# A change to a kernel

A Trainium2 kernel in Tile for eight cores. Each change is traced through the code before it is run; then its result is given, and at the end why.

## The inputs

From the reference program:

~~~python
D_MODEL = 1024
BATCH = 1
SEQ = 512
DEPTH = 1
N_META = 16
BLOCK_Q = 128
RMS_EPS = 1e-6
MLA_HEADS = 16
MLA_Q_RANK = 256
MLA_KV_RANK = 128
MLA_NOPE_DIM = 64
MLA_ROPE_DIM = 32
MLA_V_DIM = 64
MLA_WIDTH = MLA_HEADS * MLA_V_DIM
MLA_SCALE = 1.0 / math.sqrt(MLA_NOPE_DIM + MLA_ROPE_DIM)
ROPE_THETA = 10000.0
FOX_HEADS = 16
FOX_HEAD_DIM = 64
FOX_WIDTH = FOX_HEADS * FOX_HEAD_DIM
FOX_SCALE = 1.0 / math.sqrt(FOX_HEAD_DIM)
IN_SPLITS = (MLA_Q_RANK, MLA_KV_RANK, MLA_ROPE_DIM, MLA_WIDTH,
             FOX_WIDTH, FOX_WIDTH, FOX_WIDTH, FOX_HEADS, FOX_WIDTH,
             D_MODEL, D_MODEL)
IN_WIDTH = sum(IN_SPLITS)
kernel_name = 'hybrid_mla_fox_gated_merge'
_drawn_inputs = setup_float32
def setup_float32(seed: int = 0) -> dict:
    key = jax.random.key(0)
    ks = jax.random.split(key, 13)
    f32 = jnp.float32
    def gain(k, n):
        return 1.0 + 0.1 * jax.random.normal(k, (DEPTH, n), f32)
    def dense(k, fan_in, fan_out):
        return jax.random.normal(k, (DEPTH, fan_in, fan_out), f32) * fan_in ** -0.5
    return {
        'x': jax.random.normal(ks[0], (BATCH, SEQ, D_MODEL), f32),
        'meta_tokens': jax.random.normal(ks[1], (N_META, D_MODEL), f32),
        'pre_norm_g': gain(ks[2], D_MODEL),
        'w_in': dense(ks[3], D_MODEL, IN_WIDTH),
        'fox_forget_b': jax.random.uniform(ks[4], (DEPTH, FOX_HEADS), f32, 1.0, 4.0),
        'mla_q_norm_g': gain(ks[5], MLA_Q_RANK),
        'mla_kv_norm_g': gain(ks[6], MLA_KV_RANK),
        'w_uq': dense(ks[7], MLA_Q_RANK, MLA_HEADS * (MLA_NOPE_DIM + MLA_ROPE_DIM)),
        'w_ukv': dense(ks[8], MLA_KV_RANK, MLA_HEADS * (MLA_NOPE_DIM + MLA_V_DIM)),
        'w_br_mla': dense(ks[9], MLA_WIDTH, D_MODEL),
        'w_br_fox': dense(ks[10], FOX_WIDTH, D_MODEL),
        'w_out': dense(ks[11], D_MODEL, D_MODEL),
        'post_norm_g': gain(ks[12], D_MODEL),
    }
def setup_float32(seed=0):
    import zlib
    import numpy as np
    out = dict(_drawn_inputs(seed))
    spreads = {}
    factors = {}
    for name, (base, spread) in spreads.items():
        noise = np.random.default_rng([zlib.crc32(name.encode()), seed]).standard_normal(out[name].shape)
        drawn = base * np.exp(spread * noise) if base else spread * noise
        out[name] = __import__('jax').numpy.asarray(drawn.astype(out[name].dtype))
    for name, factor in factors.items():
        out[name] = (out[name] * factor).astype(out[name].dtype)
    return out
def setup_inputs():
    return {k: jnp.asarray(v).astype(jnp.bfloat16) for k, v in setup_float32(0).items()}
~~~

## The kernel

This version passes the check below. Parts that the changes do not touch are left out, as marked.

~~~python
import math
import ml_dtypes
import numpy as np
from concourse import bass, mybir
BF = mybir.dt.bfloat16
F32 = mybir.dt.float32
ACT = mybir.ActivationFunctionType
ALU = mybir.AluOpType
AX = mybir.AxisListType
D = 1024
NM = 16
S = 512
L = S + NM
EPS = 1e-6
MLA_SCALE = 1.0 / math.sqrt(96.0)
FOX_SCALE = 0.125
O_LAT, O_ZM, O_FQ, O_FK, O_FV, O_F, O_ZF, O_G = 0, 416, 1440, 2464, 3488, 4512, 4528, 5552
G8 = [list(range(8))]
# ... lines 19 to 26 left out
def _rope_tables():
    half = 16
    inv = 10000.0 ** (-np.arange(half, dtype=np.float64) / half)
    ang = np.arange(L, dtype=np.float64)[:, None] * inv[None, :]
    c, s = np.cos(ang), np.sin(ang)
    ktab = np.concatenate([c, c, -s, s], axis=1).astype(np.float32)
    cq = np.concatenate([c.T, c.T], 0)[:, NM:]
    sq = np.concatenate([-s.T, s.T], 0)[:, NM:]
    qtab = np.concatenate([cq, sq, cq, sq], 0).astype(ml_dtypes.bfloat16)
    return ktab, qtab
def kernel(tc, ins, outs):
    nc = tc.nc
    PE, DVE, SC, GP, SP = nc.tensor, nc.vector, nc.scalar, nc.gpsimd, nc.sync
    out = outs[0]
    x, meta, w_in = ins["x"], ins["meta_tokens"], ins["w_in"]
# ... lines 42 to 44 left out
    with tc.block(schedule_with_timeline_sim=True):
        with (
            tc.sbuf_pool(name="sb", bufs=1) as sb,
            tc.sbuf_pool(name="wk", bufs=2) as wk,
            tc.psum_pool(name="ps", bufs=2) as ps,
        ):
            def T(shape, dt, name):
                return sb.tile(shape, dt, name=name)
            def pbf(name, tag):
                return ps.tile([128, 1024], BF, name=name, tag=tag, bufs=2)
            def pf(name, tag):
                return ps.tile([128, 512], F32, name=name, tag=tag, bufs=2)
            def behind(ins, other):
                tc.add_manual_dep(ins.ins, other.ins.name,
                                  mybir.DependencyInfo(mybir.DependencyClass.NoSync, mybir.DependencyReason.DATA),
                                  reason="issue order")
            def after(ins, other):
                tc.add_manual_dep(ins.ins, other.ins.name,
# ... lines 63 to 66 left out
            for b in range(4):
                SP.dma_start(out=xb[b][:], in_=x[0, 128 * b:128 * (b + 1), :])
                if b == 1:
                    SP.dma_start(out=gl[0:8, :], in_=ins["pre_norm_g"][0, :].rearrange("(k p) -> k p", p=128))
# ... lines 71 to 78 left out
            SP.dma_start(out=gl[8:10, :], in_=ins["mla_q_norm_g"][0, :].rearrange("(k p) -> k p", p=128))
            SP.dma_start(out=gl[10:11, :], in_=ins["mla_kv_norm_g"][:, :])
            ktab = T([80, 64], F32, "ktab")
            SP.dma_start(out=ktab[64:80, :], in_=ktab_d[0:NM, :])
            SP.dma_start(out=ktab[0:64, :], in_=ktab_d[bass.ds(pid * 64 + NM, 64), :])
            fb = T([128, 2], BF, "fb")
            SP.dma_start(out=fb[:], in_=ins["fox_forget_b"][0:1, :].broadcast_to([128, 2]))
# ... lines 86 to 91 left out
            wfk, _ = wload("wfk", O_FK, 128)
            wfq, _ = wload("wfq", O_FQ, 128)
            wuq_r = T([128, 2, 192], BF, "wuq_r")
            SP.dma_start(out=wuq_r[:], in_=ins["w_uq"][0].rearrange("(k p) n -> p k n", p=128))
            wukv = T([128, 2, 128], BF, "wukv")
            for w in range(2):
                SP.dma_start(out=wukv[:, w, :].rearrange("p (h c) -> p h c", h=2),
                             in_=ins["w_ukv"][0].rearrange("p (h w c) -> p h w c", h=2, w=2)[:, :, w, :])
            qtab = T([128, S], BF, "qtab")
            SP.dma_start(out=qtab[:], in_=qtab_d[:, :])
            held = []
            wz = T([128, 8, 256], BF, "wz")
            held.append(SP.dma_start(out=wz[:, :, 128:256], in_=w_v[:, :, bass.ds(pid * 128 + O_ZF, 128)]))
            held.append(SP.dma_start(out=wz[:, :, 0:128], in_=w_v[:, :, bass.ds(pid * 128 + O_ZM, 128)]))
            wg, d = wload("wg", O_G, 256)
            held.append(d)
            wbr = {}
            for nm in ("w_br_mla", "w_br_fox", "w_out"):
                wbr[nm] = T([128, 8, D], BF, nm)
                v = ins[nm][0].rearrange("(k p) n -> p k n", p=128)
                for h in range(4):
                    held.append(SP.dma_start(out=wbr[nm][:, 2 * h:2 * h + 2, :], in_=v[:, 2 * h:2 * h + 2, :]))
            wout = wbr["w_out"]
            gbc = T([128, 512], BF, "gbc")
            xr = T([128, 512], BF, "xr")
            for h in range(2):
                held.append(SP.dma_start(out=gbc[64 * h:64 * h + 64, :],
                            in_=ins["post_norm_g"][0:1, 512 * h:512 * h + 512].broadcast_to([64, 512])))
# ... lines 120 to 123 left out
            SC.preload_act_table_set("natural_log_exp_and_others")
            ident = T([128, 128], BF, "ident")
            DVE.memset(ident[:], 1.0)
            GP.affine_select(out=ident[:], in_=ident[:], pattern=[[1, 128]], compare_op=ALU.is_equal, fill=0.0,
                             base=0, channel_multiplier=-1)
            W = T([128, 384], F32, "W")
            DVE.memset(W[:], 1.0)
            GP.affine_select(out=W[:], in_=W[:], pattern=[[1, 384]], compare_op=ALU.is_equal, fill=0.0,
                             base=-128, channel_multiplier=-1)
# ... lines 133 to 136 left out
            gp = pbf("gp", "mm")
            PE.transpose(gp[:, 0:8], gl[0:8, :], ident[0:8, 0:8])
            DVE.tensor_copy(out=gT[:, 0:8], in_=gp[:, 0:8])
            def power(name, src, n, c):
                t = T([128, c], F32, name + "l")
                SC.activation(out=t[0:n, :], in_=src, func=ACT.Ln)
                r = T([128, c], F32, name)
                SC.activation(out=r[0:n, :], in_=t[0:n, :], func=ACT.Exp, scale=-0.5)
                return r
            uT = T([128, 8, L], BF, "uT")
            uo = T([128, 8, 80], BF, "uo")
            for pr in range(2):
                for hf in range(2):
                    tp = pbf(f"tp{pr}{hf}", "w" if pr == 0 else "s")
                    for kk in range(4):
                        k = 4 * hf + kk
                        for b in range(2):
                            PE.transpose(tp[:, 256 * kk + 128 * b:256 * kk + 128 * b + 128],
                                         xb[2 * pr + b][:, 128 * k:128 * k + 128], ident[:])
                    c0 = NM + 256 * pr
                    for kk in range(4):
                        k = 4 * hf + kk
                        if kk < 2 or (kk == 2 and hf == 0):
                            lastD = DVE.tensor_scalar(out=uT[:, k, c0:c0 + 256], in0=tp[:, 256 * kk:256 * kk + 256],
                                              scalar1=gT[:, k:k + 1], scalar2=None, op0=ALU.mult)
                        else:
                            lastA = SC.activation(out=uT[:, k, c0:c0 + 256], in_=tp[:, 256 * kk:256 * kk + 256], func=ACT.Copy,
                                          scale=gT[:, k:k + 1])
            tp = pbf("tpo", "mm")
            for k in range(8):
                PE.transpose(tp[:, 80 * k:80 * k + 80], xo[0:80, 128 * k:128 * k + 128], ident[0:80, 0:80])
            lastD = DVE.tensor_tensor(out=uo[:], in0=tp[:, 0:640].rearrange("p (k t) -> p k t", k=8),
                              in1=gT[:, 0:8].unsqueeze(2).to_broadcast([128, 8, 80]), op=ALU.mult)
            GP.tensor_copy(out=uT[:, :, 0:NM], in_=uo[:, :, 64:80])
            sqa = T([128, D], BF, "sqa")
            sqd = T([128, D], BF, "sqd")
            for b, src, n in ((1, xb[0], 128), (2, xb[1], 128), (6, xo, 80), (3, xb[2], 128), (4, xb[3], 128)):
                if b in (1, 6, 3):
                    d = SC.activation(out=sqa[0:n, :], in_=src[0:n, :], func=ACT.Square, accum_out=ss[0:n, b:b + 1])
                    if b == 3:
                        behind(d, lastA)
                else:
                    d = DVE.scalar_tensor_tensor(out=sqd[0:n, :], in0=src[0:n, :], scalar=1.0, in1=src[0:n, :],
                                                 op0=ALU.mult, op1=ALU.mult, accum_out=ss[0:n, b:b + 1])
                    behind(d, lastD)
            mcol = T([128, 7], F32, "mcol")
            DVE.tensor_scalar(out=mcol[:], in0=ss[:], scalar1=1.0 / D, scalar2=EPS, op0=ALU.mult, op1=ALU.add)
# ... lines 184 to 186 left out
            rcol = r5[:, 1:5]
            mo = T([80, 2], F32, "mo")
            meps = T([80, 1], F32, "meps")
            DVE.tensor_scalar(out=meps[:], in0=mcol[0:80, 6:7], scalar1=EPS, scalar2=None, op0=ALU.mult)
            tri = T([128, L], BF, "tri")
            DVE.memset(tri[:].bitcast(F32), ONES2)
            GP.affine_select(out=tri[:], in_=tri[:], pattern=[[1, L]], compare_op=ALU.is_ge, fill=0.0,
                             base=0, channel_multiplier=-1)
            pair = T([128, 2, 64], F32, "pair")
            DVE.tensor_tensor(out=pair[:], in0=W[:, 128:192].unsqueeze(1).to_broadcast([128, 2, 64]),
                              in1=W[:, 192:256].unsqueeze(1).to_broadcast([128, 2, 64]), op=ALU.add)
            epst = T([128, 1], F32, "epst")
            DVE.memset(epst[:], EPS)
            KF = [T([128, L], BF, f"KF{h}") for h in range(2)]
            QF = [T([128, S], BF, f"QF{h}") for h in range(2)]
            KM = [T([128, L], BF, f"KM{h}") for h in range(2)]
            QM = [T([128, S], BF, f"QM{h}") for h in range(2)]
            VF = T([128, 5, 2, 65], BF, "VF")
            VM = T([128, 5, 2, 65], BF, "VM")
            LF = T([128, 5, 65], BF, "LF")
            PT = {(br, h): T([128, 6 * S], BF, f"P{br}{h}") for br in "fm" for h in range(2)}
            P = {k: t[:, 0:5 * S].rearrange("p (k c) -> p k c", k=5) for k, t in PT.items()}
            own0 = [(0, 64), (64, 128)]
            aug = [(64, 128), (0, 64)]
            for h in range(2):
                a, b = aug[h]
                DVE.memset(KF[h][a:b, :].bitcast(F32), ONES2)
                DVE.memset(QF[h][a:b, :], 0.0)
            DVE.memset(VF[:, :, :, 64:65], 2.0)
            DVE.memset(VM[:, :, :, 64:65], 2.0)
            DVE.memset(LF[:], 0.0)
            lat = pf("lat", "o")
            for k in range(8):
                PE.matmul(lat[0:80, 0:416], lhsT=uo[:, k, :], rhs=wlat[:, k, :], start=k == 0, stop=k == 7)
            lsq = wk.tile([128, 256], BF, name="lsq", tag="lsq", bufs=1)
            sq_ = T([80, 2], F32, "lss")
            SC.activation(out=lsq[0:80, :], in_=lat[0:80, 0:256], func=ACT.Square, accum_out=sq_[:, 0:1])
            SC.activation(out=lsq[0:80, 0:128], in_=lat[0:80, 256:384], func=ACT.Square, accum_out=sq_[:, 1:2])
            for j, n in ((0, 256), (1, 128)):
                DVE.scalar_tensor_tensor(out=mo[:, j:j + 1], in0=sq_[:, j:j + 1], scalar=1.0 / n, in1=meps[:],
                                         op0=ALU.mult, op1=ALU.add)
            ro = power("ro", mo[:], 80, 2)
            ln = T([80, 512], BF, "ln")
            DVE.tensor_scalar(out=ln[:, 0:256], in0=lat[0:80, 0:256], scalar1=ro[0:80, 0:1], scalar2=None, op0=ALU.mult)
            DVE.tensor_scalar(out=ln[:, 256:384], in0=lat[0:80, 256:384], scalar1=ro[0:80, 1:2], scalar2=None, op0=ALU.mult)
            kt1 = T([80, 32], F32, "kt1")
            kt2 = T([80, 32], F32, "kt2")
            DVE.scalar_tensor_tensor(out=kt1[:], in0=lat[0:80, 384:416], scalar=r5[0:80, 6:7], in1=ktab[:, 0:32], op0=ALU.mult,
                                     op1=ALU.mult)
            DVE.scalar_tensor_tensor(out=kt2[:, 0:16], in0=lat[0:80, 400:416], scalar=r5[0:80, 6:7], in1=ktab[:, 32:48], op0=ALU.mult,
                                     op1=ALU.mult)
            DVE.scalar_tensor_tensor(out=kt2[:, 16:32], in0=lat[0:80, 384:400], scalar=r5[0:80, 6:7], in1=ktab[:, 48:64], op0=ALU.mult,
                                     op1=ALU.mult)
            DVE.tensor_tensor(out=ln[:, 384:512].rearrange("p (r c) -> p r c", r=4),
                              in0=kt1[:].unsqueeze(1).to_broadcast([80, 4, 32]),
                              in1=kt2[:].unsqueeze(1).to_broadcast([80, 4, 32]), op=ALU.add)
            gp2 = pbf("gp2", "mm")
            PE.transpose(gp2[:, 0:11], gl[:], ident[0:11, 0:11])
            DVE.tensor_copy(out=gT[:, 8:11], in_=gp2[:, 8:11])
            tpl = pbf("tpl", "mm")
            for c in range(4):
                PE.transpose(tpl[:, 80 * c:80 * c + 80], ln[:, 128 * c:128 * c + 128], ident[0:80, 0:80])
            lat_tx = T([128, 4, 64], BF, "lat_tx")
            lat_m = T([128, 4, NM], BF, "lat_m")
            tv = tpl[:, 0:320].rearrange("p (c t) -> p c t", c=4)
            DVE.tensor_tensor(out=lat_tx[:, 0:3, :], in0=tv[:, 0:3, 0:64],
                              in1=gT[:, 8:11].unsqueeze(2).to_broadcast([128, 3, 64]), op=ALU.mult)
            lt = DVE.tensor_copy(out=lat_tx[:, 3, :], in_=tv[:, 3, 0:64])
            for d in held[0:3]:
                after(d, lt)
            DVE.tensor_tensor(out=lat_m[:, 0:3, :], in0=tv[:, 0:3, 64:80],
                              in1=gT[:, 8:11].unsqueeze(2).to_broadcast([128, 3, NM]), op=ALU.mult)
            DVE.tensor_copy(out=lat_m[:, 3, :], in_=tv[:, 3, 64:80])
            lat_rx = T([128, 8, 256], BF, "lat_rx")
            with tc.collective(replica_groups=G8, shared_outs=[lat_rx[:]], sems=1, stream="lat") as cc:
                (rs_,) = cc.sems
                inc = cc.remote_dma_broadcast_einops(lat_rx[:], lat_tx[:].rearrange("p c t -> p (c t)"), remote_sem=rs_,
                                                     repeat="R p f -> S p R f")
                cc.wait_inc(rs_, inc, acquire=[lat_rx[:]])
            lrx = lat_rx[:].rearrange("p r (c t) -> p r c t", c=4)
            R = T([128, L], F32, "R")
            rps0 = pf("rps0", "s")
            rps1 = pf("rps1", "o")
            for b in range(4):
                PE.matmul(rps0[:, 128 * b:128 * b + 128], lhsT=r5[:, b + 1:b + 2].to_broadcast([128, 128]), rhs=identf,
                          start=True, stop=True)
            PE.matmul(rps1[:, 0:NM], lhsT=r5[0:80, 6:7].to_broadcast([80, 128]), rhs=W[0:80, 192:208], start=True,
                      stop=True)
            PE.matmul(rps1[:, 64:69], lhsT=W[:, 112:240], rhs=r5[:, 1:6], start=True, stop=False)
            PE.matmul(rps1[:, 64:69], lhsT=W[:, 240:368], rhs=r5[:, 0:5], start=False, stop=False)
            PE.matmul(rps1[:, 64:65], lhsT=W[0:80, 192:320], rhs=r5[0:80, 6:7], start=False, stop=True)
            rp = T([128, 5], F32, "rp")
            DVE.tensor_copy(out=rp[:], in_=rps1[:, 64:69])
            DVE.tensor_copy(out=R[:, 0:NM], in_=rps1[:, 0:NM])
            SC.copy(out=R[:, NM:L], in_=rps0[:])
            rhalf = T([128, 4], F32, "rhalf")
            DVE.tensor_scalar(out=rhalf[:], in0=rcol[:], scalar1=0.5, scalar2=None, op0=ALU.mult)
            fl = T([128, 5, 2], F32, "fl")
            DVE.memset(fl[:, 4, :], 0.0)
            for g in range(2):
                vps = pf(f"vps{g}", "mm")
                kts = (0, 1, 2) if g == 0 else (3, 4)
                for j, kt in enumerate(kts):
                    n = 128 if kt < 4 else 16
                    for k in range(8):
                        PE.matmul(vps[0:n, 130 * j:130 * j + 130], lhsT=uT[:, k, 128 * kt:128 * kt + n], rhs=wfv[:, k, :],
                                  start=k == 0, stop=k == 7)
                for j, kt in enumerate(kts):
                    n = 128 if kt < 4 else 16
                    vv = vps[0:n, 130 * j:130 * j + 128].rearrange("p (h c) -> p h c", h=2)
                    DVE.scalar_tensor_tensor(out=fl[0:n, kt, :], in0=vps[0:n, 130 * j + 128:130 * j + 130],
                                             scalar=rp[0:n, kt:kt + 1], in1=fb[0:n, :], op0=ALU.mult, op1=ALU.add)
                    SC.activation(out=VF[0:n, kt, :, 0:64], in_=vv, func=ACT.Copy, scale=rp[0:n, kt:kt + 1])
            wuq = T([128, 2, 2, 128], BF, "wuq")
            for dst, src, h in (((0, 64), 0, 0), ((64, 96), 64, 0), ((96, 112), 80, 0), ((112, 128), 64, 0),
# ... lines 302 to 307 stand in the diff
            for h in range(2):
# ... lines 309 to 353 stand in the diff
            SC.activation(out=ab[:], in_=ab[:], func=ACT.Exp, scale=-1.0)
            SC.activation(out=ab[:], in_=ab[:], func=ACT.Ln, bias=1.0)
            lf = T([128, 10], F32, "lf")
            DVE.scalar_tensor_tensor(out=lf[:], in0=flf, scalar=0.0, in1=ab[:], op0=ALU.min, op1=ALU.subtract)
            lfv = lf[:].rearrange("p (a b) -> p a b", b=2)
            lh = T([128, 5, 4], BF, "lh")
            DVE.tensor_copy(out=lh[:, :, 0:2], in_=lfv)
# ... lines 361 to 416 stand in the diff
                DVE.reciprocal(out=rs[:], in_=sums[:, idx, :])
                DVE.tensor_tensor(out=rs[:], in0=rs[:], in1=rcol[:], op=ALU.mult)
                on = wk.tile([128, 4, 64], F32, name=f"on{br}{h}", tag="on", bufs=2)
                DVE.tensor_tensor(out=on[:], in0=ov[:, :, 0:64], in1=rs[:].unsqueeze(2).to_broadcast([128, 4, 64]),
                                  op=ALU.mult)
                DVE.tensor_tensor(out=og[br][:, :, 64 * h:64 * h + 64], in0=on[:],
                                  in1=szt[:, :, zoff + 64 * h:zoff + 64 * h + 64], op=ALU.mult)
# ... lines 424 to 482 stand in the diff
            u2 = T([128, 8, 64], F32, "u2")
            mT = T([128, 8, 64], BF, "mT")
            for br, w, off, u in (("m", wbr["w_br_mla"], 0, u1), ("f", wbr["w_br_fox"], 8, u2)):
                for hf in range(2):
                    yv = ybranch(br, w, hf)
                    a, b = 4 * hf, 4 * hf + 4
                    DVE.scalar_tensor_tensor(out=u[:, a:b, :], in0=grx[:, off + a:off + b, :], scalar=1.0, in1=yv,
                                             op0=ALU.add, op1=ALU.mult)
                    if br == "f":
                        DVE.tensor_tensor(out=mT[:, a:b, :], in0=u1[:, a:b, :], in1=u2[:, a:b, :], op=ALU.add)
# ... lines 493 to 499 stand in the diff
            SC.activation(out=sqx[:], in_=xp[:], func=ACT.Square, scale=0.5, accum_out=fss[:])
# ... lines 501 to 507 stand in the diff
            SC.activation(out=rr[:], in_=rl[:], func=ACT.Exp, scale=-0.5)
            ftx = T([128, 512], BF, "ftx")
            frx = [T([128, 8, 256], BF, f"frx{q}") for q in range(2)]
            for q in range(2):
                c = slice(256 * q, 256 * q + 256)
                DVE.scalar_tensor_tensor(out=ftx[:, c], in0=mg[:, c], scalar=rr[:], in1=xr[:, c], op0=ALU.mult,
                                         op1=ALU.add)
                with tc.collective(replica_groups=G8, shared_outs=[frx[q][:]], sems=1, stream=f"fin{q}") as cc:
                    (rs_,) = cc.sems
                    inc = cc.remote_dma_broadcast_einops(frx[q][:], ftx[:, c], remote_sem=rs_, repeat="R p f -> S p R f")
                    cc.wait_inc(rs_, inc, acquire=[frx[q][:]])
                for h in range(2):
                    c0 = 512 * h + 256 * q
                    SP.dma_start(out=out[0, :, c0:c0 + 256].rearrange("(r t) c -> t r c", t=64),
                                 in_=frx[q][64 * h:64 * h + 64, :, :])
~~~

## The check

Each version is built for the chip and then run in the instruction-level simulator with its race detector on. The run must end, and the outputs must be finite and agree with the reference within bounds. A version can fail by a data race, a semaphore race, a deadlock, NaN or inf, wrong values, a read of memory that it has not written, or a refusal by the build. The simulator fills memory that was never written with NaN and refuses most reads of bytes that still belong to an earlier tile. Tile gives a tile its slot at its first write; tiles of one tag take their slots in the order in which the code first writes them, while other ready work may be reordered; a deadlock over slots is found when the kernel is built.

## Change 1, to the kernel above

~~~diff
--- before.py
+++ after.py
@@ -302,6 +302,13 @@
                                 ((0, 32), 160, 1), ((32, 48), 176, 1), ((48, 64), 160, 1), ((64, 128), 96, 1)):
                 n = dst[1] - dst[0]
                 GP.tensor_copy(out=wuq[:, :, h, dst[0]:dst[1]], in_=wuq_r[:, :, src:src + n])
+            last = [None]
+            def chain(ins):
+                if last[0] is not None:
+                    behind(ins, last[0])
+                last[0] = ins
+            def M(*a, **k):
+                chain(PE.matmul(*a, **k))
             ckv = T([128, L], BF, "ckv")
             GP.tensor_copy(out=ckv[:, 0:NM], in_=lat_m[:, 2, :])
             DVE.tensor_copy(out=ckv[:, NM:L].rearrange("p (r t) -> p r t", r=8), in_=lrx[:, :, 2, :])
@@ -309,45 +316,6 @@
                 a, b = aug[h]
                 GP.tensor_copy(out=KM[h][a:b, 0:NM], in_=lat_m[a:b, 3, :])
                 GP.tensor_copy(out=KM[h][a:b, NM:L].rearrange("p (r t) -> p r t", r=8), in_=lrx[a:b, :, 3, :])
-            knp = pf("knp", "mm")
-            knm = pf("knm", "mm")
-            wk_n = wukv[:, 0, :]
-            PE.matmul(knp[:], lhsT=wk_n, rhs=ckv[:, NM:L], start=True, stop=True)
-            PE.matmul(knm[:, 0:NM], lhsT=wk_n, rhs=ckv[:, 0:NM], start=True, stop=True)
-            for h in range(2):
-                a, b = own0[h]
-                DVE.tensor_copy(out=KM[h][a:b, NM:L], in_=knp[a:b, :])
-                DVE.tensor_copy(out=KM[h][a:b, 0:NM], in_=knm[a:b, 0:NM])
-            for h in range(2):
-                qp = pf(f"qp{h}", "mm")
-                for c in range(2):
-                    PE.matmul(qp[:], lhsT=wuq[:, c, h, :], rhs=lrx[:, :, c, :], start=c == 0, stop=c == 1)
-                a, b = own0[h]
-                SC.copy(out=QM[h][a:b, :], in_=qp[a:b, :])
-                a, b = aug[h]
-                DVE.tensor_tensor(out=QM[h][a:b, :], in0=qp[a:b, :], in1=qtab[a:b, :], op=ALU.mult)
-            vmp = pf("vmp", "mm")
-            vmt = pf("vmt", "mm")
-            for kt in range(5):
-                n = 128 if kt < 4 else 16
-                dst = vmp[:, 128 * kt:128 * kt + 128] if kt < 4 else vmt[0:n, 0:128]
-                PE.matmul(dst, lhsT=ckv[:, 128 * kt:128 * kt + n], rhs=wukv[:, 1, :], start=True, stop=True)
-            DVE.tensor_copy(out=VM[:, 0:4, :, 0:64], in_=vmp[:].rearrange("p (k h c) -> p k h c", k=4, h=2))
-            DVE.tensor_copy(out=VM[0:16, 4, :, 0:64], in_=vmt[0:16, 0:128].rearrange("p (h c) -> p h c", h=2))
-            kps = pf("kps", "w")
-            kpm = pf("kpm", "s")
-            for k in range(8):
-                PE.matmul(kps[:], lhsT=wfk[:, k, :], rhs=uT[:, k, NM:L], start=k == 0, stop=k == 7)
-            for k in range(8):
-                PE.matmul(kpm[:, 0:NM], lhsT=wfk[:, k, :], rhs=uT[:, k, 0:NM], start=k == 0, stop=k == 7)
-            qps = pf("qps", "w")
-            for k in range(8):
-                PE.matmul(qps[:], lhsT=wfq[:, k, :], rhs=uT[:, k, NM:L], start=k == 0, stop=k == 7)
-            for h in range(2):
-                a, b = own0[h]
-                DVE.tensor_tensor(out=KF[h][a:b, NM:L], in0=kps[a:b, :], in1=R[a:b, NM:L], op=ALU.mult)
-                DVE.tensor_tensor(out=KF[h][a:b, 0:NM], in0=kpm[a:b, 0:NM], in1=R[a:b, 0:NM], op=ALU.mult)
-                DVE.tensor_tensor(out=QF[h][a:b, :], in0=qps[a:b, :], in1=R[a:b, NM:L], op=ALU.mult)
             flf = fl[:].rearrange("p a b -> p (a b)")
             ab = T([128, 10], F32, "ab")
             SC.activation(out=ab[:], in_=flf, func=ACT.Abs)
@@ -361,56 +329,69 @@
             DVE.tensor_tensor(out=lh[:, :, 2:4], in0=lfv, in1=lh[:, :, 0:2], op=ALU.subtract)
             DVE.tensor_copy(out=LF[:, :, 64:65], in_=lfv[:, :, 0:1])
             DVE.tensor_copy(out=LF[:, :, 0:1], in_=lfv[:, :, 1:2])
-            cps = pf("cps", "o")
-            ones = tri[:, 400:528]
+            kps = pf("kps", "w")
+            small = pf("small", "s")
+            knp = pf("knp", "o")
+            for k in range(8):
+                M(kps[:], lhsT=wfk[:, k, :], rhs=uT[:, k, NM:L], start=k == 0, stop=k == 7)
+            for k in range(8):
+                M(small[:, 0:NM], lhsT=wfk[:, k, :], rhs=uT[:, k, 0:NM], start=k == 0, stop=k == 7)
+            wk_n = wukv[:, 0, :]
+            M(knp[:], lhsT=wk_n, rhs=ckv[:, NM:L], start=True, stop=True)
+            M(small[:, NM:2 * NM], lhsT=wk_n, rhs=ckv[:, 0:NM], start=True, stop=True)
+            for h in range(2):
+                a, b = own0[h]
+                SC.copy(out=KM[h][a:b, NM:L], in_=knp[a:b, :])
+                DVE.tensor_copy(out=KM[h][a:b, 0:NM], in_=small[a:b, NM:2 * NM])
+            for h in range(2):
+                qp = pf(f"qp{h}", "mm")
+                for c in range(2):
+                    M(qp[:], lhsT=wuq[:, c, h, :], rhs=lrx[:, :, c, :], start=c == 0, stop=c == 1)
+                a, b = own0[h]
+                SC.copy(out=QM[h][a:b, :], in_=qp[a:b, :])
+                a, b = aug[h]
+                DVE.tensor_tensor(out=QM[h][a:b, :], in0=qp[a:b, :], in1=qtab[a:b, :], op=ALU.mult)
+            vmp = pf("vmp", "o")
             for kt in range(5):
                 n = 128 if kt < 4 else 16
-                for t in range(kt + 1):
-                    m = 128 if t < 4 else 16
-                    lt = tri[0:m, 0:n] if t == kt else ones[0:m, 0:n]
-                    PE.matmul(cps[0:n, 4 * kt:4 * kt + 4], lhsT=lt, rhs=lh[0:m, t, :], start=t == 0, stop=t == kt)
-            ncum = T([128, 5, 2], F32, "ncum")
-            ctmp = T([128, 5, 2], F32, "ctmp")
-            for (p0, p1, a, b) in ((0, 128, 0, 4), (0, 16, 4, 5)):
-                cv = cps[p0:p1, 4 * a:4 * b].rearrange("p (k c) -> p k c", c=4)
-                DVE.tensor_copy(out=ctmp[p0:p1, a:b, :], in_=cv[:, :, 0:2])
-                DVE.scalar_tensor_tensor(out=ncum[p0:p1, a:b, :], in0=cv[:, :, 2:4], scalar=-1.0, in1=ctmp[p0:p1, a:b, :],
-                                         op0=ALU.mult, op1=ALU.subtract)
-            rps = pf("rps", "s")
-            for kt in range(5):
-                n = 128 if kt < 4 else 16
-                qs = max(0, 128 * kt - NM)
-                toff = NM if kt == 0 else 0
-                PE.matmul(rps[0:65, qs:S], lhsT=LF[0:n, kt, :], rhs=tri[0:n, toff:toff + S - qs], start=kt == 0,
-                          stop=kt == 4)
-            SC.activation(out=QF[0][64:65, :], in_=rps[64:65, :], func=ACT.Copy, scale=1.0 / FOX_SCALE)
-            SC.activation(out=QF[1][0:1, :], in_=rps[0:1, :], func=ACT.Copy, scale=1.0 / FOX_SCALE)
+                dst = vmp[:, 128 * kt:128 * kt + 128] if kt < 4 else small[0:n, 128:256]
+                M(dst, lhsT=ckv[:, 128 * kt:128 * kt + n], rhs=wukv[:, 1, :], start=True, stop=True)
+            for h in range(2):
+                a, b = own0[h]
+                DVE.tensor_tensor(out=KF[h][a:b, NM:L], in0=kps[a:b, :], in1=R[a:b, NM:L], op=ALU.mult)
+                DVE.tensor_tensor(out=KF[h][a:b, 0:NM], in0=small[a:b, 0:NM], in1=R[a:b, 0:NM], op=ALU.mult)
+            DVE.tensor_copy(out=VM[:, 0:4, :, 0:64], in_=vmp[:].rearrange("p (k h c) -> p k h c", k=4, h=2))
+            DVE.tensor_copy(out=VM[0:16, 4, :, 0:64], in_=small[0:16, 128:256].rearrange("p (h c) -> p h c", h=2))
             szt = T([128, 4, 256], F32, "szt")
             sums = T([128, 4, 4], F32, "sums")
             og = {br: T([128, 4, 128], BF, "og" + br) for br in "fm"}
             otx = {br: T([128, S], BF, "otx" + br) for br in "fm"}
             orx = {br: T([128, 8, 64], BF, "orx" + br) for br in "fm"}
-            def scores(br, h, Q, K, scale):
+            ncum = T([128, 5, 2], F32, "ncum")
+            QK = {"f": (QF, KF, FOX_SCALE), "m": (QM, KM, MLA_SCALE)}
+            for t in PT.values():
+                GP.memset(t[:, S:S + 4 * 640].rearrange("p (k c) -> p k c", c=640)[:, :, 0:112], 0.0)
+            def score(br, h, kt):
                 p = P[(br, h)]
-                GP.memset(PT[(br, h)][:, S:S + 4 * 640].rearrange("p (k c) -> p k c", c=640)[:, :, 0:112], 0.0)
-                for kt in range(5):
-                    n = 128 if kt < 4 else 16
-                    qs = max(0, 128 * kt - NM)
-                    sp = pf(f"s{br}{h}{kt}", "s")
-                    PE.matmul(sp[0:n, 0:S - qs], lhsT=K[:, 128 * kt:128 * kt + n], rhs=Q[:, qs:S], start=True, stop=True)
-                    bias = ncum[0:n, kt, h:h + 1] if br == "f" else 0.0
-                    SC.activation(out=p[0:n, kt, qs:S], in_=sp[0:n, 0:S - qs], func=ACT.Exp, scale=scale, bias=bias)
-                    w = 112 if kt == 0 else n
-                    GP.affine_select(out=p[0:n, kt, qs:qs + w], in_=p[0:n, kt, qs:qs + w], pattern=[[1, w]],
-                                     compare_op=ALU.is_ge, fill=0.0, base=NM if kt == 0 else 0, channel_multiplier=-1)
-            def values(br, h, V, zoff, idx):
+                Q, K, scale = QK[br]
+                n = 128 if kt < 4 else 16
+                qs = max(0, 128 * kt - NM)
+                sp = pf(f"s{br}{h}{kt}", "s")
+                M(sp[0:n, 0:S - qs], lhsT=K[h][:, 128 * kt:128 * kt + n], rhs=Q[h][:, qs:S], start=True, stop=True)
+                bias = ncum[0:n, kt, h:h + 1] if br == "f" else 0.0
+                SC.activation(out=p[0:n, kt, qs:S], in_=sp[0:n, 0:S - qs], func=ACT.Exp, scale=scale, bias=bias)
+                w = 112 if kt == 0 else n
+                GP.affine_select(out=p[0:n, kt, qs:qs + w], in_=p[0:n, kt, qs:qs + w], pattern=[[1, w]],
+                                 compare_op=ALU.is_ge, fill=0.0, base=NM if kt == 0 else 0, channel_multiplier=-1)
+            def values(br, h):
                 p = P[(br, h)]
+                V, zoff, idx = (VF, 128, h) if br == "f" else (VM, 0, 2 + h)
                 op = pf(f"o{br}{h}", "o")
                 for qb in range(4):
                     for kt in range(qb + 2):
                         n = 128 if kt < 4 else 16
-                        PE.matmul(op[:, 65 * qb:65 * qb + 65], lhsT=p[0:n, kt, 128 * qb:128 * qb + 128],
-                                  rhs=V[0:n, kt, h, :], start=kt == 0, stop=kt == qb + 1)
+                        M(op[:, 65 * qb:65 * qb + 65], lhsT=p[0:n, kt, 128 * qb:128 * qb + 128], rhs=V[0:n, kt, h, :],
+                          start=kt == 0, stop=kt == qb + 1)
                 ov = op[:, 0:260].rearrange("p (q c) -> p q c", c=65)
                 DVE.tensor_copy(out=sums[:, idx, :], in_=ov[:, :, 64])
                 rs = wk.tile([128, 4], F32, name=f"rs{br}{h}", tag="rs", bufs=2)
@@ -424,59 +405,135 @@
             def ship(br):
                 tp = pbf("tpg" + br, "mm")
                 for qb in range(4):
-                    PE.transpose(tp[:, 128 * qb:128 * qb + 128], og[br][:, qb, :], ident[:])
+                    chain(PE.transpose(tp[:, 128 * qb:128 * qb + 128], og[br][:, qb, :], ident[:]))
                 DVE.tensor_copy(out=otx[br][:], in_=tp[:, 0:S])
                 with tc.collective(replica_groups=G8, shared_outs=[orx[br][:]], sems=1, stream="o" + br) as cc:
                     (rs_,) = cc.sems
                     inc = cc.remote_dma_broadcast_einops(orx[br][:], otx[br][:].rearrange("p (s t) -> p s t", s=8),
                                                          remote_sem=rs_, rearrange="R p S t -> S p R t")
                     cc.wait_inc(rs_, inc, acquire=[orx[br][:]])
-            scores("m", 0, QM[0], KM[0], MLA_SCALE)
-            scores("m", 1, QM[1], KM[1], MLA_SCALE)
-            scores("f", 0, QF[0], KF[0], FOX_SCALE)
-            scores("f", 1, QF[1], KF[1], FOX_SCALE)
-            for g in range(2):
-                zp = pf(f"zp{g}", "w")
-                for j in range(2):
-                    qb = 2 * g + j
-                    for k in range(8):
-                        PE.matmul(zp[:, 256 * j:256 * j + 256], lhsT=uT[:, k, NM + 128 * qb:NM + 128 * qb + 128],
-                                  rhs=wz[:, k, :], start=k == 0, stop=k == 7)
-                th = wk.tile([128, 512], F32, name=f"th{g}", tag="th", bufs=2)
-                for j in range(2):
-                    SC.activation(out=th[:, 256 * j:256 * j + 256], in_=zp[:, 256 * j:256 * j + 256], func=ACT.Tanh,
-                                  scale=rhalf[:, 2 * g + j:2 * g + j + 1])
-                DVE.scalar_tensor_tensor(out=szt[:, 2 * g:2 * g + 2, :].rearrange("p a b -> p (a b)"), in0=th[:], scalar=1.0,
-                                         in1=zp[:], op0=ALU.add, op1=ALU.mult)
-            values("m", 0, VM, 0, 2)
-            values("m", 1, VM, 0, 3)
-            ship("m")
-            values("f", 0, VF, 128, 0)
-            values("f", 1, VF, 128, 1)
-            ship("f")
             gtx = T([128, 2, S], BF, "gtx")
             grx = T([128, 16, 64], BF, "grx")
-            for j in range(2):
-                gps = pf(f"gps{j}", "w")
-                for k in range(8):
-                    PE.matmul(gps[:], lhsT=wg[:, k, 128 * j:128 * j + 128], rhs=uT[:, k, NM:L], start=k == 0, stop=k == 7)
-                th = wk.tile([128, 512], F32, name=f"tg{j}", tag="th", bufs=2)
-                DVE.tensor_tensor(out=th[:], in0=gps[:], in1=R[:, NM:L], op=ALU.mult)
-                last_tanh = SC.activation(out=gtx[:, j, :], in_=th[:], func=ACT.Tanh, scale=0.5)
-            with tc.collective(replica_groups=G8, shared_outs=[grx[:]], sems=1, stream="g") as cc:
-                (rs_,) = cc.sems
-                inc = cc.remote_dma_broadcast_einops(grx[:].rearrange("p (r j) t -> p r j t", r=8),
-                                                     gtx[:].rearrange("p j (s t) -> p j s t", s=8), remote_sem=rs_,
-                                                     rearrange="R p j S t -> S p R j t")
-                cc.wait_inc(rs_, inc, acquire=[grx[:]])
+            last_tanh = [None]
+            def filler():
+                for g in range(2):
+                    zp = pf(f"zp{g}", "w")
+                    th = wk.tile([128, 512], F32, name=f"th{g}", tag="th", bufs=2)
+                    for j in range(2):
+                        qb = 2 * g + j
+                        c = slice(256 * j, 256 * j + 256)
+                        for k in range(8):
+                            M(zp[:, c], lhsT=uT[:, k, NM + 128 * qb:NM + 128 * qb + 128], rhs=wz[:, k, :], start=k == 0,
+                              stop=k == 7)
+                            if k < 7:
+                                yield
+                        SC.activation(out=th[:, c], in_=zp[:, c], func=ACT.Tanh, scale=rhalf[:, qb:qb + 1])
+                        DVE.scalar_tensor_tensor(out=szt[:, qb, :], in0=th[:, c], scalar=1.0, in1=zp[:, c], op0=ALU.add,
+                                                 op1=ALU.mult)
+                        yield
+                for j in range(2):
+                    gps = pf(f"gps{j}", "w")
+                    for k in range(8):
+                        M(gps[:], lhsT=wg[:, k, 128 * j:128 * j + 128], rhs=uT[:, k, NM:L], start=k == 0, stop=k == 7)
+                        if k < 7:
+                            yield
+                    th = wk.tile([128, 512], F32, name=f"tg{j}", tag="th", bufs=2)
+                    DVE.tensor_tensor(out=th[:], in0=gps[:], in1=R[:, NM:L], op=ALU.mult)
+                    last_tanh[0] = SC.activation(out=gtx[:, j, :], in_=th[:], func=ACT.Tanh, scale=0.5)
+                    if j == 1:
+                        with tc.collective(replica_groups=G8, shared_outs=[grx[:]], sems=1, stream="g") as cc:
+                            (rs_,) = cc.sems
+                            inc = cc.remote_dma_broadcast_einops(grx[:].rearrange("p (r j) t -> p r j t", r=8),
+                                                                 gtx[:].rearrange("p j (s t) -> p j s t", s=8),
+                                                                 remote_sem=rs_, rearrange="R p j S t -> S p R j t")
+                            cc.wait_inc(rs_, inc, acquire=[grx[:]])
+                    yield
+            units = filler()
+            def fill(n):
+                for _ in range(n):
+                    next(units, None)
+            qps = pf("qps", "w")
+            def qmm(ks):
+                for k in ks:
+                    M(qps[:], lhsT=wfq[:, k, :], rhs=uT[:, k, NM:L], start=k == 0, stop=k == 7)
+            qmm((0, 1, 2))
+            score("m", 0, 0)
+            qmm((3, 4))
+            score("m", 0, 1)
+            qmm((5, 6))
+            score("m", 0, 2)
+            qmm((7,))
+            for h in range(2):
+                a, b = own0[h]
+                DVE.tensor_tensor(out=QF[h][a:b, :], in0=qps[a:b, :], in1=R[a:b, NM:L], op=ALU.mult)
+            cps = pf("cps", "o")
+            ones = tri[:, 400:528]
+            for kt in range(5):
+                n = 128 if kt < 4 else 16
+                for t in range(kt + 1):
+                    m = 128 if t < 4 else 16
+                    lt = tri[0:m, 0:n] if t == kt else ones[0:m, 0:n]
+                    M(cps[0:n, 4 * kt:4 * kt + 4], lhsT=lt, rhs=lh[0:m, t, :], start=t == 0, stop=t == kt)
+            score("m", 0, 3)
+            ctmp = T([128, 5, 2], F32, "ctmp")
+            for (p0, p1, a, b) in ((0, 128, 0, 4), (0, 16, 4, 5)):
+                cv = cps[p0:p1, 4 * a:4 * b].rearrange("p (k c) -> p k c", c=4)
+                DVE.tensor_copy(out=ctmp[p0:p1, a:b, :], in_=cv[:, :, 0:2])
+                DVE.scalar_tensor_tensor(out=ncum[p0:p1, a:b, :], in0=cv[:, :, 2:4], scalar=-1.0,
+                                         in1=ctmp[p0:p1, a:b, :], op0=ALU.mult, op1=ALU.subtract)
+            rps = pf("rps", "mm")
+            for kt in range(5):
+                n = 128 if kt < 4 else 16
+                qs = max(0, 128 * kt - NM)
+                toff = NM if kt == 0 else 0
+                M(rps[0:65, qs:S], lhsT=LF[0:n, kt, :], rhs=tri[0:n, toff:toff + S - qs], start=kt == 0, stop=kt == 4)
+            score("m", 0, 4)
+            score("m", 1, 0)
+            SC.activation(out=QF[0][64:65, :], in_=rps[64:65, :], func=ACT.Copy, scale=1.0 / FOX_SCALE)
+            SC.activation(out=QF[1][0:1, :], in_=rps[0:1, :], func=ACT.Copy, scale=1.0 / FOX_SCALE)
+            fill(4)
+            score("m", 1, 1)
+            fill(4)
+            score("m", 1, 2)
+            fill(4)
+            score("m", 1, 3)
+            fill(2)
+            score("m", 1, 4)
+            fill(4)
+            score("f", 0, 0)
+            values("m", 0)
+            fill(2)
+            score("f", 0, 1)
+            fill(4)
+            score("f", 0, 2)
+            fill(4)
+            score("f", 0, 3)
+            values("m", 1)
+            score("f", 0, 4)
+            score("f", 1, 0)
+            fill(4)
+            score("f", 1, 1)
+            fill(3)
+            score("f", 1, 2)
+            fill(2)
+            score("f", 1, 3)
+            fill(1)
+            score("f", 1, 4)
+            values("f", 0)
+            ship("m")
+            fill(2)
+            values("f", 1)
+            fill(5)
+            ship("f")
+            fill(64)
             pre = SC.preload_act_table_set("natural_log_exp_and_others")
-            behind(pre, last_tanh)
+            behind(pre, last_tanh[0])
             def ybranch(br, w, hf):
                 yp = pf(f"y{br}{hf}", "w")
                 for c in range(4):
                     ct = 4 * hf + c
                     for k in range(8):
-                        PE.matmul(yp[:, 64 * c:64 * c + 64], lhsT=w[:, k, 128 * ct:128 * ct + 128],
+                        M(yp[:, 64 * c:64 * c + 64], lhsT=w[:, k, 128 * ct:128 * ct + 128],
                                   rhs=orx[br][:, k, :], start=k == 0, stop=k == 7)
                 return yp[:, 0:256].rearrange("p (c t) -> p c t", c=4)
             u1 = T([128, 8, 64], F32, "u1")
@@ -493,7 +550,7 @@
             xp = pf("xp", "s")
             for k in range(8):
                 for h in range(2):
-                    PE.matmul(xp[64 * h:64 * h + 64, :], lhsT=mT[:, k, :], rhs=wout[:, k, 512 * h:512 * h + 512],
+                    M(xp[64 * h:64 * h + 64, :], lhsT=mT[:, k, :], rhs=wout[:, k, 512 * h:512 * h + 512],
                               start=k == 0, stop=k == 7)
             sqx = T([128, 512], BF, "sqx")
             fss = T([128, 1], F32, "fss")
@@ -501,7 +558,7 @@
             mg = T([128, 512], F32, "mg")
             DVE.scalar_tensor_tensor(out=mg[:], in0=xp[:], scalar=0.5, in1=gbc[:], op0=ALU.mult, op1=ALU.mult)
             fsp = pf("fsp", "o")
-            PE.matmul(fsp[:, 0:1], lhsT=pair[:].rearrange("p a b -> p (a b)"), rhs=fss[:], start=True, stop=True)
+            M(fsp[:, 0:1], lhsT=pair[:].rearrange("p a b -> p (a b)"), rhs=fss[:], start=True, stop=True)
             rl = T([128, 1], F32, "rl")
             SC.activation(out=rl[:], in_=fsp[:, 0:1], func=ACT.Ln, scale=1.0 / D, bias=epst[:])
             rr = T([128, 1], F32, "rr")
~~~

### Trace

1. Hunks in order.
 - Hunk 1 adds `last`, `chain` and `M`: each PE matmul issued through `M` gets a NoSync edge behind the previous one.
 - Hunk 2 removes the early blocks for `knp/knm`, `qp`, `vmp/vmt`, `kps/kpm/qps` and the KF/QF writes.
 - Hunk 3 re-adds them with other tags. `small` (tag "s") replaces `knm`, `kpm` and `vmt`; `knp` and `vmp` go to "o". `cps` and `rps` move down, the PT memsets move ahead of all scores, and `score(br,h,kt)` replaces `scores`.
 - Hunk 4 makes the zp and gps work a generator, `filler`, drawn on by `fill(n)`, and interleaves `score`, `values`, `ship` and `fill`.
 - Hunks 5 and 6 turn the last matmuls into `M`.

2. Bank `small`, one 2 KiB bank: columns 0:16 get `kpm` (8 matmuls, start at k=0, stop at k=7), columns 16:32 get one start/stop matmul, and columns 128:256 get one on partitions 0:16. Could a later `start=True` spoil an earlier sum? The PSUM page of the Trainium skill says `first_mm` clears the bits over the bank and not the data. Each group is closed before the next opens, so columns 0:16 keep their values. The DVE read of 16:32 and the later PE write of 128:256 share the bank, and Tile serializes same-bank pairs on two engines. This closes.

3. Slots under a forced PE order: could a tile wait for a reader that stands behind a later matmul?
 - Tag "o": `lat`, `rps1`, `knp`, `vmp`, `cps`, `om0`, `om1`, `of0`, `of1`, `fsp`. `cps` takes the slot of `knp`, whose reader `SC.copy(out=KM[h][a:b, NM:L], in_=knp[a:b, :])` needs only earlier matmuls. `om0` takes the slot of `vmp`, read by the VM copy. `om1` takes the slot of `cps`, read into `ctmp` and `ncum`.
 - Tag "s": `rps0`, `small`, `sm00`, `sm01` and so on. `sm01` needs `small` released; its last readers are the KF and VM writes on DVE, both fed by earlier matmuls.
 - Tag "w": `kps`, `qps`, `zp0`, `zp1`, `gps0`, `gps1` and so on. `zp0` needs `kps` read into KF, and `zp1` needs `qps` read into QF.
 - Tag "mm" in the chain: `qp0`, `qp1`, `rps`, `tpgm`, `tpgf`. `rps` needs QM from `qp0`.
 Every release depends on work earlier in the chain, so no slot cycle is visible.

4. Who writes the operands before the first scores? `score("m",0,0)` uses KM[0] and QM[0]: the aug halves come from `lat_m` and `lrx` and from the `qtab` product, the own halves from `knp`, `small` and `qp0`. All precede it in the code. For "f", `ncum`, `QF[0][64:65]` and `QF[1][0:1]` are written before `score("f",0,0)`. The memset gaps in P, at S + 640k with 112 columns, are tile k+1's columns from 128k to 128k+112, exactly what `values` reads left of `qs`. These accesses close.

5. Order of `szt`. Its only writer is now in `filler`: `DVE.scalar_tensor_tensor(out=szt[:, qb, :], ...)`, after the eighth matmul of each qb. Its reader is in `values`: `in1=szt[:, :, zoff + 64 * h:zoff + 64 * h + 64]`, which takes all four qb. Before the change, both zp groups were written in full ahead of `values("m", 0, VM, 0, 2)`. Do the `fill` counts still give that?
 Each `next` emits one matmul. For k=0..6 the `yield` follows the matmul; at k=7 the activation, the szt write and then the `yield` follow. So one qb takes 8 draws:
 - draw 8 writes `szt[:,0,:]`;
 - draw 16 writes `szt[:,1,:]`;
 - draw 24 writes `szt[:,2,:]`;
 - draw 32 writes `szt[:,3,:]`.
 Draws before `values("m", 0)`: `fill(4)`, `fill(4)`, `fill(4)`, `fill(2)`, `fill(4)`, a total of 18. At 18, qb=0 and qb=1 are written; qb=2 has only two of its eight matmuls, and qb=3 has none.

6. Can anything else fill `szt[:,2:4,:]`, or can the read slip later? `szt = T([128, 4, 256], F32, "szt")` has no memset in the printed lines after it. Tile derives dependencies from the access history in the order in which the code traces them. The multiply in `values("m", 0)` is traced before the writes of qb=2 and qb=3, so those writes become write-after-read successors of it and wait for it. The read therefore precedes them on every schedule, and `fill` emits nothing retroactively. The og product reads 2 × 64 fp32 values per partition that nobody has written.

7. The same at `values("m", 1)`: draws add `fill(2)`, `fill(4)` and `fill(4)`, for a total of 28. qb=2 was written at draw 24 and qb=3 is still missing until 32, so `szt[:,3,64:128]` is also read unwritten. At `values("f", 0)` the draws are 28+4+3+2+1 = 38, so all of `szt` is present and the "f" branch is sound.

8. Consequence: `og["m"]` carries the unwritten contents through `ship("m")`, `orx["m"]` and `ybranch` into the output. In this simulator those bytes are NaN, so NaN would follow if the read itself were not reported.

9. Does the fault introduce a deadlock that the build would meet first? The write of qb=2 waits for the og multiply of m0. That waits for the `om0` matmuls, which stand after draw 18 and before draw 19 in the PE chain, while the qb=2 write needs draws up to 24. The second half of `zp1`, from draw 25, waits on same-bank DVE reads by the qb=2 write, which in turn waits only on earlier PE work. The th tiles (`th0`, `th1`, `tg0`, `tg1`, two slots) free as DVE reads them. No cycle appears.

10. Remaining places. The filler has 32 + 16 = 48 draws. Through the last `fill(5)` there are 38 + 2 + 5 = 45, and `fill(64)` finishes the rest, so the "g" collective is emitted and `last_tanh[0]` is set before `behind(pre, last_tanh[0])`. `SC.copy` from `knp` reads PSUM and writes bf16 to SBUF, legal for ScalarE. The GpSimd memsets touch SBUF only.

11. Weighing: the structure, slots and banks hold. The early draws do not cover what `values("m", 0)` reads: 18 of the 32 needed, and 28 of 32 at `values("m", 1)`. This is certain on every schedule, because program order makes the read come first. The forecast is a read of never-written SBUF in `szt`, with NaN in the output as the second form in which it could be reported.

Verdict before the run: it reads memory that it has not written, or goes out of bounds (chance of passing: 3 in 100).

### Result

The version read memory that it had not written, or went out of bounds.

~~~text
concourse.bass_interp.WorkerFailure: Worker process crashed during simulation: 1 (exit code 1), 2 (exit code 1), 3 (exit code 1), 4 (exit code 1), 5 (exit code 1), 6 (exit code 1), 7 (exit code 1), 8 (exit code 1)
Worker 1 raised RuntimeError: Attempt to read data for sbuf tensor szt_487 (id: 78) accessed memory that's partially uninitialized
(The other workers' errors are in this exception's `raised`, and on stderr.)
~~~

## Trying a fix

Steps 5 to 7 found this fault. The message's `szt_487` is `szt`, partially uninitialized since 18 of 32 draws precede `values("m", 0)` and 28 precede `values("m", 1)`. Moving both calls behind the `fill(4)` that reaches draw 32 cures both and keeps the fill counts.

~~~diff
--- before.py
+++ after.py
@@ -502,5 +502,4 @@
             fill(4)
             score("f", 0, 0)
-            values("m", 0)
             fill(2)
             score("f", 0, 1)
@@ -509,8 +508,9 @@
             fill(4)
             score("f", 0, 3)
-            values("m", 1)
             score("f", 0, 4)
             score("f", 1, 0)
             fill(4)
+            values("m", 0)
+            values("m", 1)
             score("f", 1, 1)
             fill(3)
~~~

The draws 4+4+4+2+4+2+4+4+4 make 32 before both calls, so all four qb of `szt` are written. The order of the `"o"` tiles stays `cps`, `om0`, `om1`, `of0`, and each release needs only earlier matmuls. No tile is added, and the collectives keep their order. A race or a deadlock that the early read hid remains the main risk, and a small one. Chance of passing: 88 in 100.

The patched version passed the check.

The pass confirms that 32 draws before both calls close the read of `szt`, with no race or deadlock in the check; the patched version was not run on a chip. The patch cures the fault, with both moves tested together. It also moves the `om0` and `om1` matmuls behind `score("f", 1, 0)`, although only the multiply into `og` needs `szt`. The code shows no other place to mend.

## Why change 1 failed

The rule that decides the case comes from the check: for a VectorE instruction such as this multiply, a tile may be read only where it has been written. The change moved the writer, `DVE.scalar_tensor_tensor(out=szt[:, qb, :], ...)`, into `filler`, so the counts of `fill` decide what stands before a reader. In the original kernel the whole `zp` loop stood before `values("m", 0, VM, 0, 2)`. A chip would be harmed too (not run): leftover SBUF bytes would be multiplied into `og["m"]` and sent on to the output.

The trace in hindsight. The forecast was right, by the real cause. Step 5 decided it; the counts in step 7 hold too. Two statements are false. The first is in step 1: "Hunk 3 re-adds them with other tags". `kps` and `qps` keep tag "w" and `qp` keeps "mm", and `qps` with its QF writes returns in hunk 4, not hunk 3. Step 3 uses the right tags, so nothing rests on it. The second is in step 9, that the `th` tiles all "free as DVE reads them": `tg0` and `tg1` are written by VectorE and read by the `ACT.Tanh` activation on ScalarE. No later tile takes their slots, so nothing rests on that either. The message names no line, but the code fixes which read is met first: the qb=2 write of `szt` waits for the multiply in `values("m", 0)`, and the multiply in `values("m", 1)` reads what that write leaves, so the read in `values("m", 0)` comes first. The result also shows that the build got through, and the pass of the patched version bears out steps 3 and 9 for nearly the same order of tiles and matmuls.

To carry over. When writes move into a generator drawn on by counts, add up the draws before each reader and compare them with the draw that emits the last write that reader covers.
